# A change to a kernel

A Trainium2 kernel in raw Bass. Each change is traced through the code before it is run; then its result is given, and at the end why.

## The inputs

From the reference program:

~~~python
D_MODEL = 1024
BATCH = 1
SEQ = 1024
DEPTH = 1
DEC_BATCH = 8
DEC_SEQ = 4
PAST_LEN = 8192
PAGE_SIZE = 128
HEAD_DIM = 64
H_A = D_MODEL // 2 // HEAD_DIM
H_B = D_MODEL // 2 // HEAD_DIM
G_B = 2
R_B = H_B // G_B
H_TOTAL = H_A + H_B
D_MIX = H_TOTAL * HEAD_DIM
DILATED_PATTERNS = ((128, 1), (512, 4), (2048, 16))
A_WINDOW = 2048
BAND_BLOCK = 128
NSA_BLOCK = 64
NSA_TOPN = 16
NSA_WINDOW = 512
SEL_QCHUNK = 32
FORCE_SCORE = 1e4
N_BUCKETS = 32
BUCKET_MAX_DIST = 2048
D_FF = 2816
CONV_W = 3
EPS = 1e-6
NEG = -1e30
ATT_SCALE = HEAD_DIM ** -0.5
IN_SPLITS = (H_A * HEAD_DIM, H_A * HEAD_DIM, H_A * HEAD_DIM, H_B * HEAD_DIM) + (G_B * HEAD_DIM,) * 6 + (3 * H_B,)
N_IN = sum(IN_SPLITS)
kernel_name = 'hybrid_dilated_nsa_convffn_step'
~~~

The reference program's inputs, by name, type and shape:

~~~text
x_prompt: float32 [1, 1024, 1024]
x_sample: float32 [8, 4, 1024]
cache_a_k: float32 [1, 8, 2048, 8, 64]
cache_a_v: float32 [1, 8, 2048, 8, 64]
cache_win_k: float32 [1, 8, 512, 2, 64]
cache_win_v: float32 [1, 8, 512, 2, 64]
cache_cmp_k: float32 [1, 640, 128, 2, 64]
cache_cmp_v: float32 [1, 640, 128, 2, 64]
cache_slc_k: float32 [1, 640, 128, 2, 64]
cache_slc_v: float32 [1, 640, 128, 2, 64]
state_conv: float32 [1, 8, 2, 5632]
page_table: int32 [8, 64]
norm_attn: float32 [1, 1024]
w_in: float32 [1, 1024, 2840]
rel_bias: float32 [32, 16]
pe_cmp_k: float32 [1, 64, 64]
w_cmp_k1: float32 [1, 4096, 64]
w_cmp_k2: float32 [1, 64, 64]
pe_cmp_v: float32 [1, 64, 64]
w_cmp_v1: float32 [1, 4096, 64]
w_cmp_v2: float32 [1, 64, 64]
w_out: float32 [1, 1024, 1024]
norm_ffn: float32 [1, 1024]
w_up: float32 [1, 1024, 5632]
conv_w: float32 [1, 3, 5632]
conv_b: float32 [1, 5632]
w_down: float32 [1, 2816, 1024]
norm_final: float32 [1024]
~~~

## The kernel

This version passes the check below. Parts that the changes do not touch are left out, as marked.

~~~python
from contextlib import ExitStack
import numpy as np
import concourse.bass as bass
from concourse import mybir
F32 = mybir.dt.float32
I32 = mybir.dt.int32
ALU = mybir.AluOpType
ACT = mybir.ActivationFunctionType
AXX = mybir.AxisListType.X
P = 128
D = 1024
KC = D // P
SEQ = 1024
NB, NT = 8, 4
RS = NB * NT
ROWS = SEQ + RS
NTILE = SEQ // P + 1
HD = 64
# ... lines 19 to 37 left out
class Mem:
# ... lines 39 to 42 left out
    def sb(self, name, shape, dt=F32):
        return self.stack.enter_context(self.nc.sbuf_tensor(f"{self.stage}_{name}", shape, dt))
    def ps(self, name, shape):
        return self.stack.enter_context(self.nc.psum_tensor(f"{self.stage}_{name}", shape, F32))
    def sem(self, name):
        handle = self.nc.alloc_semaphore(name=f"{self.stage}_{name}")
        self.sems.append(handle)
        return handle
# ... lines 51 to 54 left out
    def block(self):
        return self.stack.enter_context(self.nc.Block())
class Selected:
    SLOT = 4096
    NTL = 8
    FAR = (LA - 512) // 512
    NX = 7
    def __init__(self, nc, m, io, scr, idx, space):
        self.io, self.scr, self.idx = io, scr, idx
        self.space = space
        self.BS = m.sb("BS", [P, 4, 512])
        self.last = m.sb("last", [32, NT])
        self.dq = m.sb("dq", [P, 4, RS])
# ... lines 68 to 70 left out
        self.s_wk = m.sem("window_keys_loaded")
# ... lines 72 to 74 left out
        self.d_q = m.sem("dilated_queries_loaded")
# ... lines 76 to 95 left out
    def load_window_bias(self, sp):
        for t in range(NT):
            for g in range(2):
                sp.dma_start(self.BW[g * NT + t:P:8, :],
                             bass.AP(self.scr["tabW"].tensor, (HA + 4 * g) * WW + PAST - LW - W0 + 3 - t,
                                     [[0, 4], [WW, 4], [1, LW + NT]])).then_inc(self.s_bw, 16)
    def load_choice(self, sp, pen):
        sp.dma_start(pen[:, :, :].rearrange("p b n -> p (b n)"),
                     bass.AP(self.scr["pen"].tensor, 0, [[0, 16], [NB * P, 8], [1, NB * P]])).then_inc(self.s_pen, 16)
# ... lines 105 to 139 left out
class Operands:
    NKIND = 3
    QT = SEQ // P
    def __init__(self, m, io, scr, space):
        self.io, self.scr = io, scr
# ... lines 145 to 149 left out
        at = lambda o, n: space[:, o:o + n]
# ... lines 151 to 154 left out
        self.V = [at(o + 2 * SEQ, SEQ).rearrange("p (t n) -> p t n", n=P) for o in slot]
        self.T = [at(6 * Selected.SLOT + i * 2 * SEQ, 2 * SEQ).rearrange("p (h n) -> p h n", h=2) for i in range(2)]
# ... lines 157 to 162 stand in the diff
        sp.dma_start(self.qL[i], self.scr["qT"][q0:q0 + P, 0:SEQ]).then_inc(self.s_ld[i], 16)
        vsrc = (self.scr if kd["v"] in self.scr else self.io)[kd["v"]].rearrange("(t p) n -> p t n", p=P)
# ... lines 165 to 181 left out
def front(nc, io, scr, pre, idx, ident, kcs, vcs, s_st, s_ps, joint, bank, block):
# ... lines 183 to 193 left out
    TH = 8
    PB = SEQ // HD
    NR = 1 + NB
    chunks = [(i, c) for i, (_, _, ln) in enumerate(tables) for c in range(ln // CH)]
    shares = [chunks[0:5], chunks[5:9], chunks[9:13]]
    jobs = []
# ... lines 200 to 205 left out
    for ch in SEQUENCE[0:4]:
# ... lines 207 to 215 left out
    for ch in SEQUENCE[4:6]:
# ... lines 217 to 222 left out
    NJ = len(jobs)
# ... lines 224 to 261 left out
    def stores(j):
# ... lines 263 to 310 left out
    with ExitStack() as stack:
# ... lines 312 to 328 left out
        bias = m.sb("bias", [P, 2])
# ... lines 330 to 336 left out
        half = pre.BS[:, 2, :]
# ... lines 338 to 342 left out
        Y = pre.space[:, 16384:24576].rearrange("p (a e) -> p a e", a=2)
# ... lines 344 to 386 left out
        s_o = m.sem("compressed_copied")
        ended = {"jobs": (s_pe, NJ), "half": (s_h, NR), "copied": (s_o, NR),
# ... lines 389 to 609 left out
        def _(act):
# ... lines 611 to 623 left out
            def copy(o, i, s):
                return nc.scalar.activation(o, i, ACT.Copy, scale=s)
# ... lines 626 to 673 left out
        def _(dve):
# ... lines 675 to 697 left out
            def turn(c):
# ... lines 699 to 704 left out
                if i == 0:
                    put = Y[:, c % 2, 0:2048].rearrange("p (h t n) -> p h t n", h=2, t=16)
                    got = ring[:, 4 + h, :, :].rearrange("p t (g h d) -> p t g h d", g=2, h=2)
                    for dh in range(2):
                        last = dve.transpose(put[:, dh, :, :].rearrange("p t (g b) -> p t g b", g=2), got[:, :, :, dh, :])
                else:
                    put = Y[:, c % 2, :].rearrange("p (h t n) -> p h t n", h=2, t=TH)
                    for k in range(4):
# ... lines 713 to 715 left out
                        got = ring[:, slot, h * TH:h * TH + TH, :].rearrange("p t (g h d) -> p t g h d", g=2, h=2)
# ... lines 717 to 757 left out
        def _(pool):
# ... lines 759 to 774 left out
            for what, n in order:
# ... lines 776 to 786 left out
                if job[0] in "nf":
                    for dst, rows, c0, width in stores(j):
                        pool.dma_start(dst, yout[0:rows, b, c0:c0 + width]).then_inc(s_st[b], 16)
                elif job[0] == "k":
                    _, ch, t, src = job
                    h0 = kT_row[ch]
                    for i in range(len(kT_cols[ch])):
                        pool.dma_start(scr["kT"][h0 * HD + i * P:h0 * HD + i * P + P, t * P:t * P + P],
                                       yout[:, b, i * P:i * P + P]).then_inc(s_st[b], 16)
                else:
# ... lines 797 to 799 left out
                    pool.dma_start(scr["qT"][q0 + c * P:q0 + c * P + P, r0:r0 + rows],
                                   yout[:, b, 0:rows]).then_inc(s_st[b], 16)
# ... lines 802 to 807 left out
def prompt_attention(nc, io, scr, mixT, wo, cv, ident, ops, s_mix, s_wo, s_cvl):
    QT = SEQ // P
# ... lines 810 to 815 left out
        it, qt = u // QT, u % QT
# ... lines 817 to 827 left out
    with ExitStack() as stack:
# ... lines 829 to 834 left out
        PT = m.sb("PT", [P, 3, 2 * SEQ + P])
# ... lines 836 to 843 left out
        psT = m.ps("psT", [P, 3, 512])
# ... lines 845 to 851 left out
        s_lg = m.sem("logits")
# ... lines 853 to 856 left out
        s_ca = m.sem("probs_t_copied_by_act")
        s_cd = m.sem("probs_t_copied_by_dve")
# ... lines 859 to 862 left out
        s_o = m.sem("unit_added")
        block = m.block()
        @block.sync
        def _(sp):
            def load(it):
                ops.load_rows(sp, it)
                ops.load_bias(sp, it)
# ... lines 870 to 875 stand in the diff
            sp.dma_start(cv[2 * NB + 3:2 * NB + 4, :], io["conv_b"][:, :]).then_inc(s_cvl, 16)
            for it in range(1, NIT):
# ... lines 878 to 883 left out
                if it == 9:
                    sp.wait_ge(ops.s_mixed, 48)
                    sp.dma_start(mixT[:, :, SEQ:ROWS], scr["mixT"].rearrange("(k p) n -> p k n", p=P)).then_inc(s_mix, 16)
        @block.tensor
        def _(pe):
            def scores(u):
                it, ki, p, qt, j0, nk = parts(u)
                i = it % 2
                for c in range(chunk0[u], chunk0[u + 1]):
                    k0 = (c - chunk0[u]) * 512
                    w = min(512, nk * P - k0)
                    if c >= 2:
                        pe.wait_ge(s_lg, 2 * (c - 1))
                    for h in range(2):
                        r = slice(h * HD, h * HD + HD)
                        pe.matmul(psS[:, c % 2, h, 0:w], qT[r, i, qt * P:qt * P + P],
                                  kT[i][r, j0 * P + k0:j0 * P + k0 + w], start=True, stop=True).then_inc(s_qk, 1)
            def transposes(u):
                nk = parts(u)[5]
                pe.wait_ge(s_ex, 2 * (u + 1))
                for b in range(bank0[u], bank0[u + 1]):
                    if b >= 3:
                        na, nd = copied(b - 2)
                        if on_dve(b - 3):
                            pe.wait_ge(s_cd, nd)
                        else:
                            pe.wait_ge(s_ca, na)
# ... lines 911 to 920 left out
            def values(u):
# ... lines 922 to 924 left out
                pe.wait_ge(s_ca, na)
                if nd:
                    pe.wait_ge(s_cd, nd)
# ... lines 928 to 956 left out
        def _(pool):
# ... lines 958 to 967 left out
            for s in range(U + 4):
# ... lines 969 to 986 left out
                if s >= 4:
                    u = s - 4
                    it, ki, p, qt, j0, nk = parts(u)
                    if ki:
# ... lines 991 to 994 left out
                        pool.tensor_tensor(o, o, tmp[:, u % 4, :], ALU.add).then_inc(s_o, 1)
        @block.scalar
        def _(act):
            for s in range(U + 3):
# ... lines 999 to 1002 left out
                if 2 <= s < U + 2:
# ... lines 1004 to 1007 left out
                    for b in range(bank0[u], bank0[u + 1]):
# ... lines 1009 to 1013 left out
                        nc.scalar.activation(PT[:, u % 3, x0:x0 + w], psT[:, b % 3, 0:w], ACT.Copy).then_inc(s_ca, 1)
# ... lines 1015 to 1022 left out
        def _(dve):
            n_mm = 0
            def logits(u):
# ... lines 1026 to 1032 left out
                for c in range(chunk0[u], chunk0[u + 1]):
# ... lines 1034 to 1036 left out
                    for h in range(2):
                        dve.tensor_tensor_reduce(L[:, u % 3, h, 512 * x:512 * x + n], psS[:, c % 2, h, 0:n],
                                                 T[it % 2][:, h, SEQ - w + 512 * x:SEQ - w + 512 * x + n], 1.0, NEG,
                                                 ALU.add, ALU.max, mx[:, u, h, x:x + 1]).then_inc(s_lg, 1)
                dve.wait_ge(s_lg, 2 * chunk0[u + 1])
# ... lines 1042 to 1051 left out
            def copies(u):
                nk = parts(u)[5]
                for b in range(bank0[u], bank0[u + 1]):
# ... lines 1055 to 1061 left out
                    dve.tensor_copy(PT[:, u % 3, x0:x0 + w], psT[:, b % 3, 0:w]).then_inc(s_cd, 1)
            def finish(u):
                it, ki, p, qt, j0, nk = parts(u)
                dve.wait_ge(s_pv, 2 * (u + 1))
                w = PT[:, u % 3, 2 * nk * P:(2 * nk + 1) * P]
                if ki == 0:
                    o = backwards(mixT[:, p, qt * P:qt * P + P])
                else:
                    o = backwards(tmp[:, u % 4, :])
                    if u >= 4 * QT + 4:
                        dve.wait_ge(s_o, u - 3 - 4 * QT)
                dve.tensor_tensor(o, psO[:, u % 2, 0:P], w, ALU.mult).then_inc(s_wt, 1)
            for s in range(U + 3):
                if s < U:
                    logits(s)
                if 2 <= s < U + 2:
                    copies(s - 2)
                if 1 <= s <= U:
# ... lines 1080 to 1086 stand in the diff
    NTL = pre.NTL
    FAR = pre.FAR
    NK = (NTL - 1) * P + NT
    NS = pre.NX
# ... lines 1091 to 1096 stand in the diff
        qs = m.sb("qs", [P, 4, RS])
        tails = m.sb("tails", [P, HB, NT])
        biasC = m.sb("biasC", [P, 4, 4, 2, NT])
# ... lines 1100 to 1105 left out
        sms = m.sb("sms", [P, 2])
        rcs = m.sb("rcs", [P, 2])
        PTs = Ps
# ... lines 1109 to 1115 stand in the diff
        hank = m.sb("hank", [P, HB, 16])
# ... lines 1117 to 1123 stand in the diff
        sm1 = m.sb("sm1", [P, QT, HB])
# ... lines 1125 to 1131 stand in the diff
        rep = m.sb("rep", [32, P])
        X = pre.X
        rowsA = pre.rowsA
        hist = pre.hist
        KT = pre.turned[:, :].rearrange("p (a j n) -> p a j n", a=2, j=4)
        PR = m.sb("PR", [P, 2, NK])
        PT = m.sb("PT", [P, NTL, P])
# ... lines 1139 to 1144 left out
        psT = bank[:, 5:7, :]
        psS = bank[:, 0:2, :].rearrange("p a n -> p (a n)")
        psO = bank[:, 7, :]
        psX = bank[:, 2:5, :]
# ... lines 1149 to 1159 left out
        s_e = m.sem("prompt_exp")
        s_n = m.sem("prompt_probs_weighted")
        s_pt = m.sem("prompt_probs_transposed")
# ... lines 1163 to 1169 stand in the diff
        d_ab = m.sem("dilated_bias_picked")
        d_h = pre.d_h
        d_rp = m.sem("selected_bias_replicated")
        d_bs = m.sem("selected_bias_copied")
        d_z = m.sem("dilated_zeroed")
        d_qx = m.sem("dilated_queries_spread")
        d_rep = m.sem("replication_ready")
# ... lines 1177 to 1180 left out
        d_qk = m.sem("half_sequence_scored")
# ... lines 1182 to 1211 left out
        LOADS = 16 * 9
        @block.gpsimd
# ... lines 1214 to 1219 stand in the diff
            pool.tensor_copy(AB[:, FAR * P:NK], rowsA[:, LA - 512:LA + NT]).then_inc(d_ab, 1)
            pool.memset(Qb[:, :, :, :, :], 0.0).then_inc(s_z, 1)
            pool.memset(kbd[:, :, :], 0.0).then_inc(s_z, 1)
            pool.memset(vbd[:, :], 0.0).then_inc(s_z, 1)
            pool.memset(Lp[:, :, :, :], NEG).then_inc(s_z, 1)
# ... lines 1225 to 1230 left out
            for h in range(HB):
# ... lines 1232 to 1236 left out
        @block.sync
        def _(sp):
# ... lines 1239 to 1243 left out
            sp.wait_ge(*ended["jobs"])
            sp.wait_ge(*ended["copied"])
# ... lines 1246 to 1249 left out
            sp.dma_start(tails[:, :, :], bass.AP(scr["tabS"].tensor, HA * SLEN + HD - 1, [[HD, NBLK], [SLEN, HB], [1, NT]])
                         ).then_inc(s_c, 16)
            sp.dma_start(rows[:, :], bass.AP(scr["tabS"].tensor, HA * SLEN + 7235, [[SLEN, HB], [HD, 16], [1, P]])
                         ).then_inc(s_c, 16)
            sp.dma_start(graws[:, :, :], scr["gates"][0:SEQ, :].rearrange("(t p) n -> p t n", p=P)).then_inc(s_c, 16)
            for sem, n in stores:
# ... lines 1256 to 1259 left out
            sp.dma_start(qp[:, :, :], scr["qT"][512:1024, 0:SEQ].rearrange("(c p) n -> p c n", p=P)).then_inc(s_c, 16)
# ... lines 1261 to 1265 left out
                load(i)
            sp.wait_ge(s_v, 17)
# ... lines 1268 to 1277 stand in the diff
            sp.dma_start(knew[:, 1, :], io["new_slc_k_s"][:, :]).then_inc(s_nl, 16)
# ... lines 1279 to 1290 stand in the diff
        @block.tensor
        def _(pe):
# ... lines 1293 to 1301 left out
            def keys(n, h):
                i = item(n // 4, 0, n % 4)
                if n == 0 and h == 0:
                    pe.wait_ge(*ended["half"])
                if h == 0:
                    pe.wait_ge(d_ld[i % NS], PER * (i // NS + 1))
                for tl in range(4 * h, 4 * h + 4):
# ... lines 1309 to 1311 left out
                    for c in range(4):
                        mm = pe.transpose(psT[:, u % 2, c * P:c * P + k], X[0:k, i % NS, tl, c * P:c * P + P],
                                          ident[0:k, 0:k])
                    mm.then_inc(d_tr, 1)
            def scores(n, h):
# ... lines 1317 to 1319 left out
                if n % 4 == 0:
                    if n == 0:
                        pe.wait_ge(*ended["by_act"])
                        pe.wait_ge(*ended["by_dve"])
                        pe.wait_ge(*ended["copied"])
                        pe.wait_ge(d_rep, 1)
                        pe.wait_ge(d_ab, 2)
                        pe.wait_ge(d_qx, 8)
# ... lines 1328 to 1335 left out
                mm.then_inc(d_qk, 1)
# ... lines 1337 to 1429 left out
            def selected_bias():
                pe.wait_ge(d_h, 16 * 12)
                for c in range(4):
                    if c == 3:
                        pe.wait_ge(d_bs, 1)
                    for q in range(4):
                        for j in range(4):
                            at = hist[:, 16 * c + 4 * j:16 * c + 4 * j + 1]
                            src = bass.AP(at.tensor, at.offset, [at.ap[0], [1, 4], [HD, 32]])
                            put = psX[32 * j:32 * j + 32, c % 3, :].rearrange("p (i n) -> p i n", i=4)
# ... lines 1440 to 1473 left out
        def key_copies(eng, copy, sem, which, n, h):
            for tl in range(4 * h + which, 4 * h + 4, 2):
                u = use["keys", n, tl]
                eng.wait_ge(d_tr, u + 1)
                if n:
                    eng.wait_ge(d_qk, 2 * (n - 1) + h + 1)
                k = P if tl < NTL - 1 else NT
                o = tl % 4 * P
                copy(KT[:, h, :, o:o + k], psT[:, u % 2, :].rearrange("p (c n) -> p c n", c=4)[:, :, 0:k]).then_inc(sem, 1)
        @block.scalar
        def _(act):
            def copy(o, i):
                return nc.scalar.activation(o, i, ACT.Copy)
            for s in range(NB + 4):
# ... lines 1488 to 1496 left out
                for g in range(2):
                    if s == 5 + 4 * g:
# ... lines 1499 to 1502 left out
                        copy(PT[:, 0:4, :], psT[:, u % 2, :].rearrange("p (t n) -> p t n", t=4)).then_inc(d_ca, 1)
                if s == 2:
                    for c in (0, 2):
# ... lines 1506 to 1508 left out
                        copy(pre.BS[:, c, :], psX[:, c, :]).then_inc(d_bs, 1)
# ... lines 1510 to 1513 left out
                if s == 3:
                    act.wait_ge(s_v, 6)
                    for t in range(2):
                        r = nc.scalar.activation(Ps[:, t, :], psX[:, 2, t * NBLK:t * NBLK + NBLK], ACT.Exp, bias=nms[:, t:t + 1], scale=1.0,
                                                 accum_out=sms[:, t:t + 1])
                    r.then_inc(s_a, 1)
                if s == 4:
                    act.wait_ge(s_d, 3)
                    nc.scalar.activation(Lp[:, :, :, :], Lp[:, :, :, :], ACT.Exp).then_inc(s_e, 1)
                if s == 5:
                    act.wait_ge(s_pe, 5)
                    nc.scalar.activation(PTs[:, :, :], psX[:, 2, 0:2 * P].rearrange("p (a n) -> p a n", a=2), ACT.Copy).then_inc(s_a, 1)
                if s == 6:
                    for half in range(2):
                        act.wait_ge(s_pt, half + 1)
                        nc.scalar.activation(PTp[:, half * 512:half * 512 + 512], psX[:, half, :], ACT.Copy).then_inc(s_cp, 1)
# ... lines 1530 to 1538 stand in the diff
                dve.wait_ge(s_pe, 1)
                for a in range(2):
                    got = psX[:, a, 0:RS * 24 // 2].rearrange("p (b t g n) -> p b g t n", b=4, t=NT, g=2)
                    for br in range(3):
                        for r in range(4):
                            put = GB[:, br, a * P:a * P + P].rearrange("p (b r g t) -> p b r g t", b=4, r=4, g=2)
                            last = dve.tensor_copy(put[:, :, r, :, :], got[:, :, :, :, 3 * r + br])
                    last.then_inc(s_v, 1)
                dve.tensor_copy(hank[:, :, :], psX[:, 0, 384:512].rearrange("p (h e) -> p h e", h=HB)).then_inc(s_v, 1)
                dve.wait_ge(s_pe, 2)
                dve.tensor_reduce(mxs[:, :], psX[:, 2, 0:2 * NBLK].rearrange("p (t n) -> p t n", t=2), AXX, ALU.max).then_inc(s_v, 1)
# ... lines 1550 to 1552 left out
            def prompt_logits():
                dve.wait_ge(s_pe, 3)
                dve.tensor_copy(TB[:, :, :], psX[:, 1, 384:512].rearrange("p (h e) -> p h e", h=HB)).then_inc(s_v, 1)
                dve.wait_ge(s_v, 7)
                for qt in range(QT):
                    nb = 2 * qt + 2
                    dve.wait_ge(s_po, 4 * (qt // 4) + 4)
                    dve.tensor_tensor(Lp[:, qt, :, 0:nb],
                                      psX[:, qt // 4, (qt % 4) * P:(qt % 4) * P + P].rearrange("p (h b) -> p h b", h=HB)[:, :, 0:nb],
                                      TB[:, :, 16 - nb:16], ALU.add).then_inc(s_L, 1)
                dve.wait_ge(s_L, QT)
                dve.tensor_reduce(mxp[:, :, :], Lp[:, :, :, :], AXX, ALU.max).then_inc(s_d, 1)
# ... lines 1565 to 1576 left out
            def prompt_weights():
                dve.wait_ge(s_e, 1)
                dve.tensor_reduce(smp[:, :, :], Lp[:, :, :, :], AXX, ALU.add).then_inc(s_d, 1)
# ... lines 1580 to 1587 left out
                Pall = Lp[:, :, :, :].rearrange("p q h b -> p (q h) b")
                dve.tensor_tensor(Pall, Pall, rgp[:, :, :].rearrange("p q h -> p (q h)").unsqueeze(2).to_broadcast([P, QT * HB, 16]),
                                  ALU.mult).then_inc(s_n, 1)
            def choice():
                dve.wait_ge(s_pe, 4)
                dve.tensor_copy(score[0][:, 1:NBLK - 1], psX[0:NR, 0, 1:NBLK - 1]).then_inc(s_v, 1)
                dve.memset(score[0][:, 0:1], 1e4)
                dve.memset(score[0][:, NBLK - 1:NBLK + 1], 1e4).then_inc(s_v, 1)
                for i in range(2):
                    dve.wait_ge(s_v, 12 + 2 * i)
                    dve.max(top8[:, i, :], score[i][:, :]).then_inc(s_v, 1)
                    dve.wait_ge(s_v, 13 + 2 * i)
# ... lines 1600 to 1617 stand in the diff
                        dve.wait_ge(d_pv, g + 1)
                        dve.wait_ge(d_rc, g + 1)
# ... lines 1620 to 1622 left out
                    if s == 7 + 4 * g:
                        u = use["out", g]
                        dve.wait_ge(d_tr, u + 1)
                        flat = psT[:, :, :].rearrange("p a n -> p (a n)")
                        for h2 in range(2):
                            r = slice(h2 * HD, h2 * HD + HD)
                            at = flat[r, u % 2 * 512 + h2 * NT:u % 2 * 512 + h2 * NT + 1]
                            got = bass.AP(at.tensor, at.offset, [at.ap[0], [P + 8, 4], [32, 4], [1, NT]])
                            last = dve.tensor_copy(mixA[r, :, 4 * g:4 * g + 4, :].rearrange("p c j t -> p j c t"), got)
# ... lines 1632 to 1637 stand in the diff
                        dve.tensor_reduce(mx[:, g:g + 1], psS[:, 0:NK], AXX, ALU.max).then_inc(d_mx, 1)
                        dve.wait_ge(d_mx, g + 1)
                        dve.tensor_scalar(nm[:, g:g + 1], mx[:, g:g + 1], -1.0, None, ALU.mult).then_inc(d_nm, 1)
                if s < NB:
                    key_copies(dve, dve.tensor_copy, d_cd, 1, s, 1)
                for g in range(2):
                    if s == 5 + 4 * g:
# ... lines 1645 to 1650 left out
                        got = psT[:, u % 2, :].rearrange("p (t n) -> p t n", t=4)
                        dve.tensor_copy(PT[:, 4:7, :], got[:, 0:3, :])
                        dve.tensor_copy(PT[0:NT, 7, :], got[0:NT, 3, :]).then_inc(d_cd, 1)
                if s == 2:
                    for c in (1, 3):
                        dve.wait_ge(d_rp, c + 1)
                        dve.wait_ge(d_bs, c)
                        dve.tensor_copy(pre.BS[:, c, :], psX[:, c % 3, :]).then_inc(d_bs, 1)
                if s == 2:
                    dve.wait_ge(s_c, LOADS)
                    dve.wait_ge(s_z, 5)
                    for g in range(2):
                        h = slice(g * HD, g * HD + HD)
                        dve.tensor_copy(Qb[h, :, :, g, :], qs[h, :, :].rearrange("p r (b t) -> p b r t", t=NT)).then_inc(s_q, 1)
                    for t in range(NT):
                        got = tails[:, :, NT - 1 - t].rearrange("p (g r) -> p r g", g=2)
                        for g in range(2):
                            last = dve.tensor_copy(biasC[:, :, :, g, t], got[:, :, g].unsqueeze(1).to_broadcast([P, 4, 4]))
# ... lines 1669 to 1677 left out
                if s == 6:
                    dve.wait_ge(s_pe, 6)
                    dve.tensor_tensor(mixB[:, :], psX[:, 2, 0:256], GB[:, 0, :], ALU.mult).then_inc(s_v, 1)
# ... lines 1681 to 1689 stand in the diff
    NSK, NSV = 6, 6
    N = 4 * 512
    LROW = N + NT
# ... lines 1693 to 1703 stand in the diff
        mt = m.sb("mt", [P, NB])
        nm = m.sb("nm", [P, NB])
# ... lines 1706 to 1723 left out
        S = m.sb("S", [NB, 32])
# ... lines 1725 to 1729 left out
        psT = m.ps("psT", [P, 3, 512])
# ... lines 1731 to 1733 left out
        BP = [work[:, 2 * LROW + a * N:2 * LROW + a * N + N].rearrange("p (c n) -> p c n", c=4) for a in range(2)]
# ... lines 1735 to 1741 left out
        s_bp = m.sem("bias_with_choice")
        s_tr = m.sem("bank_transposed")
        s_ca = m.sem("bank_copied_by_act")
        s_cd = m.sem("bank_copied_by_dve")
# ... lines 1746 to 1758 left out
        s_lg = m.sem("chunk_logits")
# ... lines 1760 to 1768 left out
        block = m.block()
# ... lines 1770 to 1794 left out
        def wait_copied(eng, u):
            a, d = copied(u)
            if on_act[u]:
                eng.wait_ge(s_ca, a)
            else:
                eng.wait_ge(s_cd, d)
        def wait_all_copied(eng, u):
            a, d = copied(u)
            if a:
                eng.wait_ge(s_ca, a)
            if d:
                eng.wait_ge(s_cd, d)
        @block.sync
        def _(sp):
# ... lines 1809 to 1813 left out
            sp.wait_ge(s_qk, NB * NQ - 1)
            ops.load_bias(sp, 0)
            sp.wait_ge(s_f, 10)
            for g in range(2):
                sp.dma_start(scr["mixT"][512 + g * 256:768 + g * 256, :].rearrange("(r d) n -> d r n", d=HD),
                             mix[g * HD:g * HD + HD, :, :, :].rearrange("p r b t -> p r (b t)")).then_inc(ops.s_mixed, 16)
        @block.gpsimd
        def _(pool):
            def keys(b, c):
                n = b * NQ + c
                if n >= NSK:
                    pool.wait_ge(s_tr, use["keys", (n - NSK) // NQ, (n - NSK) % NQ, 3] + 1)
# ... lines 1826 to 1828 left out
            def values(b, c):
                n = b * NQ + c
                if n >= NSV:
                    pool.wait_ge(s_pv, (n - NSV) // NQ + 1)
                elif n >= 4:
                    pool.wait_ge(s_wp, 1)
                pool.sem_inc(s_free, 1)
# ... lines 1836 to 1861 stand in the diff
                if u >= 3:
                    wait_copied(pe, u - 3)
            def window_keys():
                pe.wait_ge(s_nl, 32)
                pe.wait_ge(pre.s_wk, 32)
                u = use["new",]
                for x in range(2):
                    mm = pe.transpose(psT[:, u % 3, x * RS:x * RS + RS], knew[:, x, :], ident[0:RS, 0:RS])
                mm.then_inc(s_tr, 1)
                for b in range(NB):
                    u = use["window", b]
                    bank_free(u)
                    for t in range(4):
                        mm = pe.transpose(psT[:, u % 3, t * P:t * P + P], pre.key(4 + b // 4)[:, b % 4 * 4 + t, :], ident[:, :])
                    mm.then_inc(s_tr, 1)
            def new_scores():
                wait_all_copied(pe, use["new",])
                for b in range(NB):
                    mm = pe.matmul(psV[0:32, 3, b * NT:b * NT + NT], Qb[:, b, :, :, :].rearrange("p r g t -> p (r g t)"),
# ... lines 1881 to 1935 left out
            def scores(b, c):
# ... lines 1937 to 1940 left out
                if b:
                    pe.wait_ge(s_lg, n - NQ + 1)
# ... lines 1943 to 1974 left out
            def merge():
# ... lines 1976 to 1980 left out
                pe.transpose(psT[0:NB, u % 3, P:2 * P], sm[:, :], ident[:, :]).then_inc(s_tr, 1)
# ... lines 1982 to 1988 left out
                pe.transpose(psT[:, u % 3, 0:NB], esum[:, :], ident[0:NB, 0:NB]).then_inc(s_tr, 1)
# ... lines 1990 to 2013 left out
        def key_copies(eng, mine, copy, b, c):
            n = b * NQ + c
            for j in range(4):
# ... lines 2017 to 2024 left out
                copy(KT[:, n % 2, j, :], psT[:, u % 3, :]).then_inc(s_ca if mine else s_cd, 1)
        def prob_copies(eng, mine, copy, b):
            for c in range(5):
                u = use["probs", b, c]
                if on_act[u] != mine:
# ... lines 2030 to 2033 left out
                if c < 4:
                    r = copy(PT[:, 4 * c:4 * c + 4, :].rearrange("p a n -> p (a n)"), psT[:, u % 3, :])
                else:
                    r = copy(PTn[:, :], psT[0:NT, u % 3, 0:P])
                r.then_inc(s_ca if mine else s_cd, 1)
        def window_copies(eng, mine, copy):
            u = use["new",]
            if on_act[u] == mine:
                eng.wait_ge(s_tr, u + 1)
                copy(KnT[:, :, :].rearrange("p a n -> p (a n)"), psT[:, u % 3, 0:2 * RS]).then_inc(s_ca if mine else s_cd, 1)
            for b in range(NB):
# ... lines 2045 to 2051 stand in the diff
                if on_act[u] == mine:
                    eng.wait_ge(s_tr, u + 1)
                    copy(PTw[:, w, :, :].rearrange("p a n -> p (a n)"), psT[:, u % 3, :]).then_inc(s_ca if mine else s_cd, 1)
            u = use["wnew",]
            if on_act[u] == mine:
                eng.wait_ge(s_tr, u + 1)
                copy(PTx[:, :, :].rearrange("p a n -> p (a n)"), psT[0:NT, u % 3, 0:2 * P]).then_inc(s_ca if mine else s_cd, 1)
        @block.scalar
        def _(act):
            def copy(o, i):
                return nc.scalar.activation(o, i, ACT.Copy)
            window_copies(act, True, copy)
            for b in range(NB + 1):
                for c in range(NQ):
                    if b < NB:
                        key_copies(act, True, copy, b, c)
                    if b == 0 and c == 0:
                        for w in range(2):
                            act.wait_ge(s_wn, 2 * w + 2)
                            nc.scalar.activation(LWn[:, w, :], LWn[:, w, :], ACT.Exp, bias=nmw[:, w:w + 1], scale=1.0,
# ... lines 2072 to 2079 left out
                    if b >= 1 and c == 2:
                        prob_copies(act, True, copy, b - 1)
                    if 1 <= b < NB and c == 3:
                        act.wait_ge(s_pv, b)
                        copy(OV[:, b - 1, :], psV[:, 0, :]).then_inc(s_ov, 1)
# ... lines 2085 to 2087 left out
            copy(OV[:, NB - 1, :], psV[:, 0, :]).then_inc(s_ov, 1)
        @block.vector
        def _(dve):
            def window_softmax(w):
# ... lines 2092 to 2098 left out
                dve.wait_ge(s_wl, 2 * w + 2)
                dve.tensor_tensor(mtw[:, w:w + 1], mxw[:, w, 0:1], mxw[:, w, 1:2], ALU.max).then_inc(s_wn, 1)
                dve.wait_ge(s_wn, 2 * w + 1)
# ... lines 2102 to 2113 stand in the diff
                                         ALU.add, ALU.max, mx[:, b, c:c + 1]).then_inc(s_lg, 1)
                if c == NQ - 1:
                    dve.wait_ge(s_lg, n + 1)
# ... lines 2117 to 2123 left out
            dve.tensor_tensor(Ln[0:32, :, :], psV[0:32, 3, 0:RS].rearrange("p (b t) -> p b t", t=NT),
                              pre.last[:, :].unsqueeze(1).to_broadcast([32, NB, NT]), ALU.add).then_inc(s_ln, 1)
            dve.wait_ge(s_ln, 1)
            dve.tensor_reduce(mx[:, :, 4], Ln[:, :, :], AXX, ALU.max).then_inc(s_mn, 1)
            for b in range(NB + 1):
                for c in range(NQ):
# ... lines 2130 to 2134 left out
                    n = b * NQ + c - 1
# ... lines 2136 to 2152 left out
            dve.tensor_copy(st[:, :, :], psT[0:NB, u % 3, 0:2 * P].rearrange("p (a n) -> p a n", a=2)).then_inc(
# ... lines 2154 to 2157 left out
            dve.tensor_tensor(ds[:, :].rearrange("p (j q) -> p j q", j=4), st[:, 0, :].rearrange("p (j q) -> p j q", j=4),
                              nmin[:, :].unsqueeze(1).to_broadcast([NB, 4, 32]), ALU.subtract).then_inc(s_f, 1)
# ... lines 2160 to 2166 left out
            dve.tensor_tensor(esum[:, :].rearrange("p (j q) -> p j q", j=4), es[:, :].rearrange("p (j q) -> p j q", j=4),
                              rS[:, :].unsqueeze(1).to_broadcast([NB, 4, 32]), ALU.mult).then_inc(s_f, 1)
            u = use["weights",]
            dve.wait_ge(s_tr, u + 1)
            dve.tensor_copy(wg[:, :], psT[:, u % 3, 0:NB]).then_inc(s_cd, 1)
            wait_copied(dve, u)
            dve.wait_ge(s_st4, 1)
            dve.tensor_tensor(stackW[:, :, :], stack4[:, :].unsqueeze(1).to_broadcast([P, NB, 32]),
                              wg[:, :].unsqueeze(2).to_broadcast([P, NB, 32]), ALU.mult).then_inc(s_f, 1)
# ... lines 2176 to 2180 left out
            dve.tensor_tensor(mixB[:, :], mixB[:, :], o1[:, 0, :], ALU.add).then_inc(s_f, 1)
# ... lines 2182 to 2186 left out
def ffn(nc, io, scr, G, spare, mixT, wo, aw, cv, ident, s_mix, s_wo, s_cvl, s_moved):
# ... lines 2188 to 2197 left out
    with ExitStack() as stack:
        m = Mem(nc, stack, "ff")
        hx = m.sb("hx", [P, 7, KH, H])
        work = spare[:, 0:5 * D]
        S = spare[:, 5 * D:5 * D + 2 * NB * (NT + 2)].rearrange("p (v b t) -> p v b t", v=2, b=NB)
# ... lines 2203 to 2228 left out
        Y = work[:, D:5 * D].rearrange("p (t n) -> p t n", t=4)
# ... lines 2230 to 2271 left out
        def through(x, j, g=1):
# ... lines 2273 to 2364 left out
        s_st = [m.sem(f"y_stored{i}") for i in range(5)]
        block = m.block()
# ... lines 2367 to 2747 left out
        def _(dve):
# ... lines 2749 to 2921 left out
            for t in range(4):
                dve.wait_ge(s_p5, t + 1)
                dve.wait_ge(s_q0[t], 32)
                got = blocks(ps[:, 4 + t, :])
                dve.tensor_tensor(Zhi[t], got, Zhi[t], ALU.add).then_inc(s_z5, 1)
                dve.tensor_tensor(Q[t], got, Q[t], ALU.add).then_inc(s_q5, 1)
# ... lines 2928 to 2955 left out
            for t in range(4):
                dve.wait_ge(s_p7, t + 1)
                dve.wait_ge(s_st[t], 16)
                dve.wait_ge(s_z4, t + 1)
                dve.wait_ge(s_zh, t + 1)
                got = blocks(ps[:, 4 + t, :])
                dve.tensor_tensor(blocks(Y[:, t, lo]), got, Zlo[t], ALU.add).then_inc(s_da, 1)
                dve.tensor_tensor(blocks(Y[:, t, hi]), got, Zhi[t], ALU.add).then_inc(s_da, 1)
                norm(5 + t)
def hybrid_step(nc, io, scr):
# ... lines 2966 to 2969 left out
    ident = whole.sb("ident", [P, P])
    ops = Operands(whole, io, scr, space)
    s_st = [whole.sem(f"stored{i}") for i in range(5)]
    s_ps = whole.sem("prompt_compressed_stored")
    s_nl = whole.sem("new_keys_loaded")
# ... lines 2975 to 2977 left out
    with ExitStack() as stack:
        m = Mem(nc, stack, "sample")
        idx = m.sb("idx", [P, 4, NB], I32)
        kcs = m.sb("kcs", [P, NB, P])
        vcs = m.sb("vcs", [P, NB, P])
        pre = Selected(nc, Mem(nc, stack, "sel"), io, scr, idx, space)
        with ExitStack() as both:
            joint = Mem(nc, both, "joint")
            bank = joint.ps("bank", [P, 8, 512])
            block = joint.block()
            total, ended = front(nc, io, scr, pre, idx, ident, kcs, vcs, s_st, s_ps, joint, bank, block)
            Qb = m.sb("Qb", [P, NB, 4, 2, NT])
            mixB = m.sb("mixB", [P, NB * 32])
# ... lines 2991 to 2997 stand in the diff
    G = space[:, 0:n].rearrange("p (k n) -> p k n", n=ROWS)
    mixT = space[:, 0:KC * ROWS].rearrange("p (k n) -> p k n", k=KC)
# ... lines 3000 to 3002 left out
    prompt_attention(nc, io, scr, mixT, wo, cv, ident, ops, s_mix, s_wo, s_cvl)
# ... lines 3004 to 3071 left out
    arrays, io = {}, {}
    for name, a in given.items():
        arrays[f"in_{name}"] = np.ascontiguousarray(a)
        io[name] = nc.dram_tensor(f"in_{name}", a.shape, mybir.dt.from_np(a.dtype), kind="ExternalInput").ap()
    for name, (shape, _) in OUTPUTS.items():
        io[name] = nc.dram_tensor(f"out_{name}", shape, F32, kind="ExternalOutput").ap()
    scr = {name: nc.dram_tensor(f"scr_{name}", shape, F32, kind="Internal").ap() for name, shape in SCRATCH.items()}
# ... lines 3079 to 3081 left out
~~~

## The check

Each version is built for the chip and then run in the instruction-level simulator with its race detector on. The run must end, and the outputs must be finite and agree with the reference within bounds. A version can fail by a data race, a semaphore race, a deadlock, NaN or inf, wrong values, a read of memory that it has not written, or a refusal by the build. The simulator fills memory that was never written with NaN and refuses most reads of bytes that still belong to an earlier tile.

## Change 1, to the kernel above

~~~diff
--- before.py
+++ after.py
@@ -157,6 +157,7 @@
         self.mix = at(slot[1] + 3 * SEQ, 4 * NB * NT).rearrange("p (r b t) -> p r b t", r=4, b=NB)
         self.s_ld = [m.sem(f"pair_loaded{i}") for i in range(2)]
         self.s_mixed = m.sem("sample_mix_stored")
+        self.s_mixc = m.sem("prompt_compressed_kept")
     def load_rows(self, sp, it):
         kd, p, i = self.kinds[it // 4], it % 4, it % 2
         q0 = (kd["q0"] + 2 * p) * HD
@@ -870,6 +871,7 @@
             load(1)
             sp.dma_start(flip[:, :], io["c_flip"][:, :]).then_inc(s_gl, 16)
             sp.dma_start(gates[:, :, :], scr["gates"][0:SEQ, :].rearrange("(t p) n -> p t n", p=P)).then_inc(s_gl, 16)
+            sp.wait_ge(ops.s_mixc, 16 * QT)
             sp.dma_start(mixT[:, 4:, 0:SEQ], scr["mixc"].rearrange("(c p) n -> p c n", p=P)).then_inc(s_mc, 16)
             sp.dma_start(cv[0:2 * NB, :], io["state_conv"][:, :]).then_inc(s_cvl, 16)
             sp.dma_start(cv[2 * NB:2 * NB + 3, :], io["conv_w"][:, :]).then_inc(s_cvl, 16)
@@ -1080,7 +1082,7 @@
                     reciprocals(s - 1)
                 if s >= 3:
                     finish(s - 3)
-def compressed_and_dilated(nc, io, scr, mixB, GB, Qb, pre, ident, kcs, vcs, knew, s_nl, s_mixed, stores, ended, joint, bank, block):
+def compressed_and_dilated(nc, io, scr, mixB, GB, Qb, pre, ident, kcs, vcs, knew, s_nl, s_mixed, s_mixc, stores, ended, joint, bank, block):
     QT = SEQ // P
     NBLK = PAST // HD
     NR = NB * NT * 2
@@ -1091,6 +1093,8 @@
     PER = 16 * (FAR + 2)
     with ExitStack() as stack:
         m = Mem(nc, stack, "cd", joint)
+        qp = m.sb("qp", [P, 4, SEQ])
+        Lp = m.sb("Lp", [P, QT, HB, 16])
         flip = m.sb("flip", [P, P])
         rsum = m.sb("rsum", [P, 2, NR])
         ones = m.sb("ones", [1, P])
@@ -1109,7 +1113,6 @@
         score = [early[0:NR, 4 * NBLK:5 * NBLK + 1]] + [m.sb(f"score{i}", [NR, NBLK + 1]) for i in (1, 2)]
         top8 = m.sb("top8", [NR, 2, 8])
         pen = m.sb("pen", [NR, NBLK])
-        qp = m.sb("qp", [P, 4, SEQ])
         kbd = m.sb("kbd", [P, 2, 32])
         vbd = m.sb("vbd", [P, 512])
         rows = m.sb("rows", [P, P])
@@ -1117,7 +1120,6 @@
         TB = m.sb("TB", [P, HB, 16])
         graws = m.sb("graws", [P, QT, 24])
         gsig = graws
-        Lp = m.sb("Lp", [P, QT, HB, 16])
         mxp = m.sb("mxp", [P, QT, HB])
         mcp = m.sb("mcp", [P, QT, HB])
         smp = m.sb("smp", [P, QT, HB])
@@ -1125,7 +1127,8 @@
         rcp = m.sb("rcp", [P, QT, HB])
         rgp = m.sb("rgp", [P, QT, HB])
         PTp = qp[:, 0, :]
-        outp = qp[:, 1:3, :].rearrange("p a (h n) -> p (a h) n", h=2)
+        outp = [qp[:, 1 + n // 2, n % 2 * 512:n % 2 * 512 + 512] for n in range(6)]
+        outp += [Lp[:, 4 * n:4 * n + 4, :, :].rearrange("p q h b -> p (q h b)") for n in range(2)]
         dq = pre.dq
         QX = m.sb("QX", [P, NB, 4, 32])
         AB = m.sb("AB", [32, NK])
@@ -1163,7 +1166,6 @@
         s_cp = m.sem("prompt_transposed_copied")
         s_pv = m.sem("prompt_out_in_psum")
         s_o = [m.sem("prompt_out_by_dve"), m.sem("prompt_out_by_act")]
-        s_st = [m.sem(f"prompt_stored{i}") for i in range(4)]
         s_out = m.sem("choice_stored")
         d_q = pre.d_q
         d_b = pre.d_b
@@ -1214,6 +1216,14 @@
         def _(pool):
             pool.wait_ge(*ended["copied"])
             pool.memset(QX[:, :, :, :], 0.0).then_inc(d_z, 1)
+            pool.wait_ge(d_q, 16)
+            pool.wait_ge(d_z, 1)
+            for h2 in range(2):
+                r = slice(h2 * HD, h2 * HD + HD)
+                for j in range(4):
+                    put = QX[r, j:NB:4, :, j * 8 + h2 * NT:j * 8 + h2 * NT + NT]
+                    got = dq[r, :, :].rearrange("p c (g j t) -> p g j c t", g=2, t=NT)[:, :, j, :, :]
+                    pool.tensor_copy(put, got).then_inc(d_qx, 1)
             pool.wait_ge(d_b, 16 * NT)
             pool.tensor_copy(AB[:, 0:FAR * P].rearrange("p (m f) -> p m f", f=4),
                              rowsA[:, 0:LA - 512].rearrange("p (m x) -> p m x", x=16)[:, :, 0:4]).then_inc(d_ab, 1)
@@ -1268,10 +1278,6 @@
             sp.dma_start(bass.AP(scr["pen"].tensor, 0, [[P, NB], [NB * P, 8], [1, P]]), pen[:, :]).then_inc(s_out, 16)
             for i in range(12, 16):
                 load(i)
-            for n in range(QT):
-                half, ch = n // 4, n % 4
-                sp.wait_ge(s_o[n % 2], n // 2 + 1)
-                sp.dma_start(scr["mixc"][ch * P:ch * P + P, half * 512:half * 512 + 512], outp[:, n % 4, :]).then_inc(s_st[n % 4], 16)
             sp.wait_ge(s_out, 16)
             pre.load_choice(sp, kcs)
             sp.dma_start(knew[:, 0, :], scr["s_w"][:, 0:P]).then_inc(s_nl, 16)
@@ -1279,12 +1285,13 @@
             sp.wait_ge(d_tr, use["keys", NB - 1, NTL - 1] + 1)
             for x in range(2):
                 sp.dma_start(pre.key(4 + x).rearrange("p (b t) c -> p b t c", b=4),
-                             io["cache_win_k"][4 * x:4 * x + 4, :, :].rearrange("b (t p) c -> p b t c", p=P)).then_inc(pre.s_wk, 16)
+                             io["cache_win_k"][4 * x:4 * x + 4, :, :].rearrange("b (p t) c -> p b t c", t=4)).then_inc(pre.s_wk, 16)
+            for n in range(QT):
+                half, ch = n // 4, n % 4
+                sp.wait_ge(s_o[n % 2], n // 2 + 1)
+                sp.dma_start(scr["mixc"][ch * P:ch * P + P, half * 512:half * 512 + 512], outp[n]).then_inc(s_mixc, 16)
             sp.wait_ge(d_qk, 2 * NB)
-            pre.load_window_bias(sp)
             pre.load_new_values(sp)
-            for i in range(4):
-                sp.wait_ge(s_st[i], 16 * QT // 4)
             sp.wait_ge(d_cd, copied(use["out", 1])[1])
             sp.dma_start(scr["mixT"][0:512, 0:RS].rearrange("(c p) n -> p c n", p=P),
                          mixA[:, :, :, :].rearrange("p c b t -> p c (b t)")).then_inc(s_mixed, 16)
@@ -1530,9 +1537,9 @@
                 if s in (7, 8):
                     for n in range(4 * (s - 7) + 1, 4 * (s - 7) + 4, 2):
                         act.wait_ge(s_pv, n + 1)
-                        if n >= 4:
-                            act.wait_ge(s_st[n % 4], 16)
-                        nc.scalar.activation(outp[:, n % 4, :], psX[:, 1, :], ACT.Copy).then_inc(s_o[1], 1)
+                        nc.scalar.activation(outp[n], psX[:, 1, :], ACT.Copy).then_inc(s_o[1], 1)
+            act.wait_ge(d_qk, 2 * NB)
+            pre.load_window_bias(act)
         @block.vector
         def _(dve):
             def gates_and_block_logits():
@@ -1600,18 +1607,6 @@
                     dve.match_replace(score[i + 1][:, :], top8[:, i, :], score[i][:, :], -1e9).then_inc(s_v, 1)
                 dve.wait_ge(s_v, 16)
                 dve.tensor_scalar(pen[:, :], score[2][:, 0:NBLK], -1e8, NEG, ALU.is_gt, ALU.mult).then_inc(s_v, 1)
-            dve.wait_ge(*ended["jobs"])
-            dve.tensor_copy(rep[:, :].rearrange("p (c j e) -> p c j e", c=4, j=4),
-                            ident[0:32, 0:32].rearrange("p (c e) -> p c e", c=4).unsqueeze(2).to_broadcast([32, 4, 4, 8])
-                            ).then_inc(d_rep, 1)
-            dve.wait_ge(d_q, 16)
-            dve.wait_ge(d_z, 1)
-            for h2 in range(2):
-                r = slice(h2 * HD, h2 * HD + HD)
-                for j in range(4):
-                    put = QX[r, j:NB:4, :, j * 8 + h2 * NT:j * 8 + h2 * NT + NT]
-                    got = dq[r, :, :].rearrange("p c (g j t) -> p g j c t", g=2, t=NT)[:, :, j, :, :]
-                    dve.tensor_copy(put, got).then_inc(d_qx, 1)
             for s in range(NB + 4):
                 for g in range(2):
                     if s == 6 + 4 * g:
@@ -1632,6 +1627,11 @@
                         last.then_inc(d_cd, 1)
                 if s < NB:
                     key_copies(dve, dve.tensor_copy, d_cd, 1, s, 0)
+                if s == 0:
+                    dve.wait_ge(*ended["jobs"])
+                    dve.tensor_copy(rep[:, :].rearrange("p (c j e) -> p c j e", c=4, j=4),
+                                    ident[0:32, 0:32].rearrange("p (c e) -> p c e", c=4).unsqueeze(2).to_broadcast([32, 4, 4, 8])
+                                    ).then_inc(d_rep, 1)
                 for g in range(2):
                     if s == 4 + 4 * g:
                         dve.wait_ge(d_qk, 8 * g + 8)
@@ -1681,9 +1681,7 @@
                 if s in (7, 8):
                     for n in range(4 * (s - 7), 4 * (s - 7) + 4, 2):
                         dve.wait_ge(s_pv, n + 1)
-                        if n >= 4:
-                            dve.wait_ge(s_st[n % 4], 16)
-                        dve.tensor_copy(outp[:, n % 4, :], psX[:, 0, :]).then_inc(s_o[0], 1)
+                        dve.tensor_copy(outp[n], psX[:, 0, :]).then_inc(s_o[0], 1)
 def sample_selected(nc, io, scr, mixB, GB, Qb, idx, pre, ident, pen, OV, knew, s_nl, ops):
     NQ = 4
     TQ = HD // NQ
@@ -1693,11 +1691,11 @@
     NW = LW + NT
     with ExitStack() as stack:
         m = Mem(nc, stack, "sb")
+        PT = m.sb("PT", [P, TQ, P])
+        work = m.sb("work", [P, 2 * LROW + 2 * N])
         stack4 = m.sb("stack4", [P, 32])
         KT = pre.space[:, 6 * 4096:7 * 4096].rearrange("p (a j n) -> p a j n", a=2, j=4)
-        work = m.sb("work", [P, 2 * LROW + 2 * N])
         BS = pre.BS
-        PT = m.sb("PT", [P, TQ, P])
         PTn = m.sb("PTn", [NT, P])
         Ln = m.sb("Ln", [P, NB, NT])
         mx = m.sb("mx", [P, NB, 5])
@@ -1836,26 +1834,25 @@
                 pool.indirect_dma_start(
                     pre.value(n % NSV).rearrange("p t c -> p (t c)"), None, pre.caches[1],
                     bass.IndirectOffsetOnAxis(ap=idx[:, c, b:b + 1], axis=0)).then_inc(s_vl[n % NSV], 16)
-            def bias(b):
-                if b == 0:
+            def bias(b, c):
+                if b == 0 and c == 0:
                     pool.wait_ge(s_pen, 16)
                 if b >= 2:
-                    pool.wait_ge(s_lg, 4 * (b - 1))
-                out = BP[b % 2].rearrange("p c (i n) -> p (c i) n", i=4)
-                pool.tensor_tensor(out, BS[:, :, :].rearrange("p c (i n) -> p (c i) n", i=4),
-                                   pen[:, b:b + 1, :].to_broadcast([P, TQ, P]), ALU.add).then_inc(s_bp, 1)
+                    pool.wait_ge(s_lg, NQ * (b - 2) + c + 1)
+                out = BP[b % 2][:, c, :].rearrange("p (i n) -> p i n", i=4)
+                pool.tensor_tensor(out, BS[:, c, :].rearrange("p (i n) -> p i n", i=4),
+                                   pen[:, b:b + 1, :].to_broadcast([P, 4, P]), ALU.add).then_inc(s_bp, 1)
             pool.memset(Ln[:, :, :], NEG).then_inc(s_z, 1)
             for c in range(NQ):
                 values(0, c)
-            bias(0)
+                bias(0, c)
             for b in range(1, NB + 1):
                 for c in range(NQ):
                     if b < NB:
                         keys(b, c)
+                        bias(b, c)
                     if b >= 2:
                         values(b - 1, c)
-                    if c == 1 and b < NB:
-                        bias(b)
         @block.tensor
         def _(pe):
             def bank_free(u):
@@ -2045,7 +2042,8 @@
                 u = use["window", b]
                 if on_act[u] == mine:
                     eng.wait_ge(s_tr, u + 1)
-                    copy(KT[:, b // 4, b % 4, :], psT[:, u % 3, :]).then_inc(s_ca if mine else s_cd, 1)
+                    copy(KT[:, b // 4, b % 4, :].rearrange("p (n t) -> p t n", t=4),
+                         psT[:, u % 3, :].rearrange("p (t n) -> p t n", t=4)).then_inc(s_ca if mine else s_cd, 1)
         def window_prob_copies(eng, mine, copy):
             for w in range(2):
                 u = use["wprobs", w]
@@ -2102,12 +2100,13 @@
                 dve.tensor_scalar(nmw[:, w:w + 1], mtw[:, w:w + 1], -1.0, None, ALU.mult).then_inc(s_wn, 1)
             def logits(b, c):
                 n = b * NQ + c
+                dve.wait_ge(s_bp, n + 1)
                 if c == 0:
-                    dve.wait_ge(s_bp, b + 1)
                     if b >= 2:
                         dve.wait_ge(s_tr, use["probs", b - 2, 4] + 1)
                     if b == 0:
                         dve.wait_ge(s_mn, 1)
+                        dve.wait_ge(ops.s_mixc, 16 * (SEQ // P))
                     dve.tensor_copy(L[b % 2][:, N:LROW], Ln[:, b, :]).then_inc(s_lc, 1)
                 dve.wait_ge(s_qk, n + 1)
                 dve.tensor_tensor_reduce(L[b % 2][:, c * 512:c * 512 + 512], psS[:, c, :], BP[b % 2][:, c, :], 1.0, NEG,
@@ -2991,7 +2990,7 @@
             GB = m.sb("GB", [P, 3, NB * 32])
             knew = m.sb("knew", [RS, 2, P])
             pre.share(m.sb("turned", [P, 4096]))
-            compressed_and_dilated(nc, io, scr, mixB, GB, Qb, pre, ident, kcs, vcs, knew, s_nl, ops.s_mixed,
+            compressed_and_dilated(nc, io, scr, mixB, GB, Qb, pre, ident, kcs, vcs, knew, s_nl, ops.s_mixed, ops.s_mixc,
                                    list(zip(s_st, total)), ended, joint, bank, block)
         sample_selected(nc, io, scr, mixB, GB, Qb, idx, pre, ident, kcs, vcs, knew, s_nl, ops)
     n = NFF * ROWS
~~~

### Trace

1. The hunks, in order.
- `Operands`: new semaphore `s_mixc`, allocated in `whole`.
- `prompt_attention`, SP: `wait_ge(ops.s_mixc, 16 * QT)` before the `mixc` load.
- Signature gains `s_mixc`.
- `qp` and `Lp` move to the head of the `cd` allocations.
- `outp` becomes eight slots: six in `qp`, two in `Lp`.
- `s_st` of `cd` is removed.
- The `QX` spread moves from DVE to Pool (`d_q`, `d_z`, `d_qx`).
- SP: `mixc` stores move behind the window-key loads and increment `s_mixc`; the end waits on `s_st` go; window keys load as `(p t)`; `load_window_bias` leaves SP.
- ACT: copies into `outp[n]` without the `s_st` wait; issues `load_window_bias` after `d_qk >= 16`.
- DVE: the `rep` copy and `ended["jobs"]` move into `s == 0`; copies into `outp[n]`.
- `sample_selected`: `PT` and `work` are allocated first; `bias(b, c)` works per chunk; window `KT` copy is permuted; `logits` waits on `s_bp >= n + 1` and on `s_mixc`.
- The call passes `ops.s_mixc`.

2. `s_mixc` count. Eight stores add 16 each, 128. Both waits use 128 (`16 * QT`, `16 * (SEQ // P)`), the full count, so no partial sum can meet them. The `mixc` load in `prompt_attention` is ordered behind all eight stores.

3. `outp` slots 0 to 5. n=0: `qp[:,1,0:512]`; n=3: `qp[:,2,512:1024]`; n=4: `qp[:,3,0:512]`; n=5: `qp[:,3,512:1024]`. Is `qp[:,3]` still read as queries? The write follows `s_pv >= 5`. That matmul needs `PTp` (`s_cp`), which follows `s_pt`, `s_n`, `s_e`, `s_d`, `s_L`, and `prompt_logits` waits on `s_po >= 8` at qt=7. The score matmuls that read `qp` are finished by then. The PE lines themselves are left out.

4. `outp` slots 6 and 7. Each is 4·8·16 = 512 elements of `Lp`, matching `psX[:, x, :]`. `Lp` is last read by the transposes counted in `s_pt`. ACT waits for `s_pt >= 2` at s=6 before its write of slot 7 at s=8. DVE writes slot 6 after `s_pv >= 7`; n=6 is half 1, whose product needs the second half of `PTp`, copied after `s_pt >= 2`. Each slot is written once, so the `s_st` waits removed from ACT and DVE guarded a reuse that no longer exists.

5. Store order on SP. Store n waits on `s_o[n % 2] >= n // 2 + 1`: n=0 needs 1 from DVE, n=7 needs 4 from ACT. ACT and DVE no longer depend on any store, so moving the stores behind `d_tr` at `keys, NB-1, NTL-1` adds no cycle.

6. Pool spread of `QX`. Operands `QX` and `dq` are SBUF, legal for GpSimd. The memset is followed by `d_z >= 1`, and `dq` is covered by `d_q >= 16`. The Trainium skill, GPSIMD Engine Reference, states that consecutive Pool instructions are no barrier between cores; the `d_z` wait supplies one. The eight copies write disjoint columns or partitions: j=0,h2=0 columns 0:4; j=3,h2=1 columns 28:32. Shapes are [64,2,4,4] on both sides. `d_qx` reaches 8, and `scores` waits for 8.

7. `rep` copy at s=0. DVE first runs `key_copies(..., 0, 0)`, waiting on `d_tr`. PE `keys(0,0)` waits on `ended["half"]` and `d_ld`, not on `d_rep`; `d_rep` is needed only in `scores(0, ·)`, which needs `KT[:,0]` anyway. No cycle. What went with the old position: `ended["jobs"]` no longer precedes DVE's first `KT` write and `psT` read. PE issued all job matmuls before the key transposes, and matmuls complete in program order per the Trainium skill, TensorE: Matmul & The Clock Gate, so `d_tr` implies them. `turned` is allocated after `front` with the stage buffers released and may share bytes with them; whether ACT or a store still uses those bytes depends on lines left out.

8. `load_window_bias` on ACT. ACT is a legal DMA queue, eight DMAs still add to `s_bw`, and the `d_qk >= 16` wait is carried over. SP had also passed the `stores` waits; `tabW`'s writer is not printed. ACT stands behind `d_qk`, which lies downstream of SP loads issued after those waits.

9. Window keys. New layout: `key[p, b, t]` holds position 4p+t. Transpose t puts position 4p+t at column t·128+p. The copy views the source as `(t n)` and the destination as `(n t)`, so source column t·128+n lands at column 4n+t, the natural position. `KT` ends as before. The views have shape [128,4,128] on both sides.

10. `bias(b, c)`. `s_bp` counts n+1 in order b·4+c. The slot `BP[b % 2][:, c]` was last read by `logits(b-2, c)`, which brings `s_lg` to 4(b−2)+c+1: b=2,c=0 needs 1; b=7,c=3 needs 24. That equals the wait. Cycle test: `keys(b,c)` waits for transposes of chunk n−6, and `values(b-1,c)` for `s_pv` of at most batch b−2 (n'=4(b−1)+c, n'−6 gives index b−3 or b−2). Those need logits of batch b−1 or earlier, whose biases are already issued. At b=0, `values(0,c)` has n<4 and no wait. `logits(0,0)` waits on `s_mixc`, whose stores are all issued in the earlier block.

11. The stores can now be in flight when the `cd` block ends. The old `sp.wait_ge(s_st[i], ...)` kept `outp` alive; now the buffers are released and `sample_selected` reuses the bytes. Offsets per partition, taking both stacks to grow from a nearby base: `qp` covers 0 to 16384 bytes, with slots from 4096; `Lp` covers 16384 to 20480. In `sb`, `TQ` = 16, so `PT` covers 0 to 8192; `LROW` = 2052, so the two `L` rows cover 8192 to 24608, and `BP` starts at 24608. The bases differ: `cd` starts above `Qb` (1024), `mixB` (1024), `GB` (3072), `knew` (1024), `turned` (16384) and `front`'s leftovers if these stay allocated, and those tensors belong to `m`, whose stack also outlives `sb`, so both stages start at the same place. Slots 0 and 1 fall in `PT`, the rest in `L[0]` and `L[1]`; `BP`, written by Pool without an `s_mixc` wait, lies beyond 20480.

12. Writers of those bytes. `L[0]` is first written in `logits(0,0)` after `dve.wait_ge(ops.s_mixc, 128)`. `L[1]` is written later in DVE's stream, behind the same wait. `PT` is written in `prob_copies`, after probability transposes that follow the logits. `BP` starting at offset `2 * LROW` agrees with `L` occupying the front of `work`. Whether `LWn`, `PTw` or another window buffer aliases `PT` or the front of `work` is decided by lines left out. The reorder adds no space.

13. Weighing. No printed line gives a certain fault. Counts on `s_mixc`, `s_bp`, `s_lg`, `d_qx` and `s_o` agree, and the key permutation cancels. The riskiest new access is the `mixc` store reading `outp` while `sample_selected` writes `PT` and `work`; `dve.wait_ge(ops.s_mixc, 16 * (SEQ // P))` with the reordered allocations closes it. The remaining possibility is a data race through an unprinted alias, in step 7 or step 12. The forecast is a pass.

Verdict before the run: it passes the check (chance of passing: 66 in 100).

### Result

The version failed with a data race.

~~~text
RaceCondition: Serialization hazard (Pool instruction with Q7 core 0 writing SBUF partitions 64-79 then Pool instruction with Q7 core 4 writing SBUF partitions 64-79): the earlier instruction is Pool instruction #234 and engine Pool is only synchronized with Pool instructions through #226 when the current instruction issues; two Q7 cores both reading, or both writing, the same 16 SBUF partitions at the same time can corrupt data and hang the Pool engine (seen on trn2 hardware). Make the Pool engine wait for the earlier instruction's completion before it issues the current one.
Earlier instruction:
I-3036 :  PL TensorCopy out=[dt.float32@cd_QX_set+65948:[[1024, 64], [512, 2], [32, 4], [1, 4]]] in=[dt.float32@sel_dq_set+8204:[[128, 64], [16, 2], [32, 4], [1, 4]]]  update:S[cd_dilated_queries_spread]++1
Current instruction:
I-3040 :  PL Memset out=[dt.float32@sample_Qb_set:[[256, 128], [1, 256]]] mode=Const constant=0  update:S[cd_zeroed]++1
~~~

## Trying a fix

The message names two Pool instructions with no wait between them that covers the first. The earlier, #234, is the last spread copy: output offset 65948 = 64·1024 + 412, and 412 = 3·128 + 28, so h2=1, j=3. Its operands start at partition 64, so Q7 core 0 serves partitions 64-79. The current one is the memset of `Qb`, which starts at partition 0 and gives 64-79 to core 4. Pool is synchronized only through #226, the `QX` memset awaited by `d_z`; the eight copies are #227 to #234. The change set this off by moving the spread to Pool; step 6 saw only the hazard before it. The repair must await all eight `d_qx` increments before the first 128-partition memset. The `AB` copies between touch partitions 0-31, served by cores 0 and 1 as in the memset.

~~~diff
--- before.py
+++ after.py
@@ -1229,4 +1229,5 @@
                              rowsA[:, 0:LA - 512].rearrange("p (m x) -> p m x", x=16)[:, :, 0:4]).then_inc(d_ab, 1)
             pool.tensor_copy(AB[:, FAR * P:NK], rowsA[:, LA - 512:LA + NT]).then_inc(d_ab, 1)
+            pool.wait_ge(d_qx, 8)
             pool.memset(Qb[:, :, :, :, :], 0.0).then_inc(s_z, 1)
             pool.memset(kbd[:, :, :], 0.0).then_inc(s_z, 1)
~~~

The eight copies are the only printed increments of `d_qx`, so 8 means every spread copy has completed; later Pool memsets stand behind the same wait. It waits only on earlier Pool work, so it adds no cycle and no space. The remaining risk is a fault that the first message hid: an unprinted alias of the released `outp` bytes in `sample_selected`, or the moved `ended["jobs"]` wait against `turned`. Neither is visible in the printed lines, so a pass is likely. Chance of passing: 77 in 100.

The patched version passed the check.

The run confirms that waiting for all eight `d_qx` increments before the `Qb` memset is enough for the check; the patched version was not run on a chip. The patch cures the fault with real ordering. It gives up the overlap of the spread's tail with that memset and keeps the whole change. The same wait right after the spread loop would serve too, but would also hold back the `AB` copies.

## Why change 1 failed

The rule comes from the message: two Q7 cores must not both write, or both read, the same 16 SBUF partitions without a Pool wait for the earlier instruction's completion between them, even in different tensors. On trn2 such a meeting has been seen to corrupt data and hang the engine, as the message says; whether the cores meet depends on timing. In the original kernel the memset was safe because the copies ran on DVE.

The trace in hindsight. Step 6 went wrong. It rested on "The eight copies write disjoint columns or partitions" and on the `d_z` wait, which orders only what precedes the copies. It assumed that Pool instructions conflict only through shared bytes, and never looked at the Pool instructions after the copies.

Step 11 contradicts itself: "The bases differ", then "both stages start at the same place". Its offsets recount correctly. The alias races that steps 7 and 12 left open would turn on lines that the patched version keeps, and the simulator reported none there. Step 13 carries the error of step 6 on: "No printed line gives a certain fault" and "The remaining possibility is a data race through an unprinted alias" are false, because both racing instructions are printed, with no Pool wait that orders them, and they share no bytes.

To carry over. When an instruction moves onto Pool, check the Pool instructions before and after it that write, or read, the same partitions as it does but start at another partition, in any tensor. Between the two, look for a Pool wait that cannot pass until the earlier one has completed.
